# A change to a kernel

A Trainium2 kernel in raw Bass. Each change is traced through the code before it is run; then its result is given, and at the end why.

## The inputs

From the reference program:

~~~python
D_MODEL = 1024
BATCH = 1
SEQ = 512
DEPTH = 2
CHUNK = 64
Q_BLOCK = 128
N_A_LAYERS = DEPTH // 2
N_B_LAYERS = DEPTH - N_A_LAYERS
HEAD_DIM = 64
FOX_HEADS = D_MODEL // HEAD_DIM
DIFF_HEADS = D_MODEL // (2 * HEAD_DIM)
DIFF_V_DIM = 2 * HEAD_DIM
D_FF = 2816
CONV_WIDTH = 3
ROPE_THETA = 10000.0
LN_EPS = 1e-5
RMS_EPS = 1e-5
DN_ALPHA = (2 * DEPTH) ** 0.25
DN_BETA = (8 * DEPTH) ** -0.25
DEPTH_2 = 1
GRID_W = 64
N_Q_HEADS = 8
N_KV_HEADS = 2
Q_PER_KV = N_Q_HEADS // N_KV_HEADS
ATTN_WIDTH = N_Q_HEADS * HEAD_DIM
KV_WIDTH = N_KV_HEADS * HEAD_DIM
AXIAL_DIM = HEAD_DIM // 2
SSD_D_INNER = D_MODEL
SSD_HEADDIM = 64
SSD_HEADS = SSD_D_INNER // SSD_HEADDIM
SSD_GROUPS = 2
SSD_HEADS_PER_GROUP = SSD_HEADS // SSD_GROUPS
SSD_STATE = 128
CONV_K = 5
CHUNK_2 = 128
CONV_CH = SSD_D_INNER + 2 * SSD_GROUPS * SSD_STATE
N_BRANCH = 2
D_FF_2 = ((8 * D_MODEL // 3 + 255) // 256) * 256
EPS = 1e-6
D_IN_PROJ = sum(IN_SPLITS)
_drawn_inputs = setup_inputs
def setup_inputs(seed=0):
    out = dict(first_inputs(seed))
    for name, value in second_inputs(seed + 1).items():
        if name != "x":
            out[name + "_2"] = value
    return out
def setup_inputs(seed=0):
    import zlib
    import numpy as np
    out = dict(_drawn_inputs(seed))
    spreads = {}
    factors = {'b_subln_g': 7.14,
     'ffn_conv_b': 3.825,
     'q_norm_2': 8.0,
     'k_norm_2': 8.0,
     'conv_b_2': 3.475}
    for name, (base, spread) in spreads.items():
        noise = np.random.default_rng([zlib.crc32(name.encode()), seed]).standard_normal(out[name].shape)
        drawn = base * np.exp(spread * noise) if base else spread * noise
        out[name] = __import__('jax').numpy.asarray(drawn.astype(out[name].dtype))
    for name, factor in factors.items():
        out[name] = (out[name] * factor).astype(out[name].dtype)
    return out
~~~

## The kernel

This version passes the check below. Parts that the changes do not touch are left out, as marked.

~~~python
import math
import numpy as np
import concourse.bass as bass
from concourse import mybir
F32 = mybir.dt.float32
F32R = mybir.dt.float32r
BF16 = mybir.dt.bfloat16
ALU = mybir.AluOpType
ACT = mybir.ActivationFunctionType
AX = mybir.AxisListType.X
S = 512
D = 1024
FF = 22
K = 1024
# ... lines 15 to 69 left out
def unit_places():
    at, out = 0, {}
# ... lines 72 to 76 left out
def small_table():
# ... lines 78 to 85 left out
    at, out = 0, {}
# ... lines 87 to 96 left out
    blk = np.kron(np.eye(2), np.full((64, 64), 1.0 / 64)).astype(np.float32)
# ... lines 98 to 111 left out
    fp = np.concatenate([ident, upper, lower, mean, blk, ones] + tabs, 1).astype(np.float32)
    masks = np.concatenate([np.eye(128), causal, chunk] + [mf] * 4 + [mb] * 4, 1).astype(np.float32)
    return fp, masks
# ... lines 115 to 123 stand in the diff
    "cst": (("ca", 1), ("cd", 1)),
    "hi": (("hi", 1),),
# ... lines 126 to 134 left out
    "fl": (("flip", 1),),
    "ft": (("pth", 1), ("ptl", 1)),
    "tu": (("turn", 1), ("oh", 1), ("ol", 1)),
# ... lines 138 to 152 left out
    "dr1": (("rotd", 1), ("rots", 1)),
    "dr2": (("rotp", 1),),
# ... lines 155 to 160 left out
    "dfl": (("flip", 1),),
# ... lines 162 to 167 left out
    "cqe": (("csq", 1), ("cqe", 1)),
    "cvev": (("vev", 1), ("cdt", 1)),
    "cp1": (("csm", 1), ("cst1", 1), ("crs", 1)),
# ... lines 171 to 177 stand in the diff
    "cx1": (("cxi", 1),),
    "cxh": (("cxa", 1),),
    "cxm": (("cxm", 1),),
    "cxt": (("turn", 1), ("cxo", 1)),
# ... lines 182 to 195 left out
    "yt": (("turn", 1), ("ytd", 1), ("yh", 1), ("yl", 1)),
    "cye": (("cye", 1),),
}
class Tile:
    def __init__(self, parts, c, w, bank, src, chunk=None):
        self.parts, self.c, self.w, self.bank, self.src, self.chunk = parts, c, w, bank, src, chunk
        self.free, self.incs, self.first_x, self.first_w, self.full = None, set(), {}, {}, None
class Agenda:
    def __init__(self):
        self.steps, self.tiles, self.order, self.bank_of, self.free_of = [], [], [], {}, {}
        self.unit_end, self.count, self.tile_of, self.high_of = {}, {}, {}, {}
    def number(self):
        total = {}
        for step in self.steps:
            for name, n in raised(step, self.tiles):
                total[name] = total.get(name, 0) + n
# ... lines 212 to 217 stand in the diff
    k = step[0]
    if k == "lo":
# ... lines 220 to 230 left out
    if k == "cfl":
        return (("flip", 1), ("pta" if step[2] % 4 else "ptd", 1))
    if k == "va":
        return (("pv", 1),) + ((("oh", 1), ("ol", 1)) if step[2] == 3 else ())
    if k == "cva":
        return (("pv", 1),) + ((("o", 1),) if step[2] == 3 else ())
    if k == "dva":
        return (("pv", 1),)
    if k == "acc":
        _, n, j, mean = step
# ... lines 241 to 247 left out
def staggered(items, stages, lags):
    for n in range(len(items) + lags[-1]):
        for s in reversed(range(len(stages))):
            if 0 <= n - lags[s] < len(items):
                yield from stages[s](items[n - lags[s]])
# ... lines 253 to 274 left out
def agenda():
    ag = Agenda()
    steps, tiles, order = ag.steps, ag.tiles, ag.order
    places, _ = unit_places()
    sequence = unit_sequence()
    freed = [None] * 8
# ... lines 281 to 284 left out
    beside = [None, 0.0, 0.0]
    chore_due = [0.0]
    chores, together_chores = [], []
    seen = set()
    def put(*step):
        steps.append(step)
        return step
    def at_bank(step, bank):
        ag.bank_of[step] = bank
        ag.free_of[step] = freed[bank]
# ... lines 295 to 314 left out
    def alongside(gen, rate):
        beside[0], beside[1], beside[2] = gen, rate, 0.0
# ... lines 317 to 327 left out
    def until(cond):
        while not cond():
            chore()
            next(beside[0], None)
# ... lines 332 to 337 left out
        beside[0] = None
# ... lines 339 to 392 left out
    def lin_fm(key, src, widths=(128, 128), together=False, before=None, evac=None):
        banks = [pick() for _ in widths]
        i, t0 = take(key), len(tiles)
        made = [(i, k) for k in range(places[key][1])]
        for j, w in enumerate(widths):
            tiles.append(Tile(made, sum(widths[:j]), w, banks[j], src))
        if together:
            for kk in range(len(made)):
                if before is not None:
                    before(kk)
                step_of_two(t0, kk)
                tick()
                tick()
            if evac is not None:
                evac(0, t0)
                evac(1, t0 + 1)
            return [t0, t0 + 1]
        for j in range(len(widths)):
            for kk in range(len(made)):
                step_of("mm", t0 + j, kk)
                tick()
            if evac is not None:
                evac(j, t0 + j)
        return list(range(t0, t0 + len(widths)))
    def lin_begun(key, src):
# ... lines 418 to 420 left out
        ts = lin_fm(key, src, together=True, before=reached)
# ... lines 422 to 465 left out
        freed[6] = ("srs", ("stat2", n, mean))
# ... lines 467 to 497 left out
        freed[6] = ("rps", put("rps", n))
        known[0] = True
    def residual(n, j, t):
        freed[tiles[t].bank] = ("res", put("res", n, j, t))
        accumulate(n, j, True)
    def fox():
# ... lines 504 to 527 left out
        def scores(it):
# ... lines 529 to 550 left out
        def flip(it):
# ... lines 552 to 556 left out
        def values(it):
# ... lines 558 to 577 left out
        alongside(rounds([(h, i) for h in range(16) for i in range(4)], [flip, scores, power, diag, taken, values], LAGF), RATES[0])
        for kind, i in [("q", 1), ("q", 2), ("v", 1), ("q", 3), ("q", 4), ("v", 2), ("q", 5), ("q", 6), ("v", 3), ("q", 7)]:
# ... lines 580 to 587 left out
        beside[1] = RATES[5]
        return lin_begun(("ao", 0), "aO")
    def attn_out(name, src, n, begun=None):
# ... lines 591 to 594 left out
    def ffn_up(lay):
        waiting, scaled = [], [lay != "2"]
# ... lines 597 to 612 left out
    def diff():
        units, sent, done, cut = {"q": 0, "v": 0}, [0], [0], [0, 0]
        turns, held = {"fl": 0, "sc": 0}, set()
# ... lines 616 to 648 left out
        def scores(it):
# ... lines 650 to 667 left out
        def flip(it):
# ... lines 669 to 697 left out
        def values(it):
# ... lines 699 to 703 left out
            if kb == 3:
                freed[7] = ("dob", put("dob", h))
                done[0] = h + 1
                chores.append(sums(h))
# ... lines 708 to 714 left out
        alongside(rounds([(h, i) for h in range(8) for i in range(4)], [flip, scores, power, shares, mix, taken, values], LAGD), RATES[1])
        for kind, i in [("q", 2), ("v", 1), ("q", 3), ("q", 4), ("q", 5), ("q", 6), ("v", 2), ("q", 7), ("v", 3)]:
            if kind == "q":
                qkunit(i)
            else:
                if i >= 2:
                    until(lambda: done[0] >= 2 * i - 2)
                vunit(i)
        beside[1] = RATES[6]
# ... lines 724 to 730 stand in the diff
            left()
        def left():
            while scaled[0] and waiting:
# ... lines 734 to 770 stand in the diff
            freed[b] = ("exp", s)
            yield
        def flip(it):
            s, b = ("cfl",) + it, 4 + it[1] % 2
            at_bank(s, b)
            put(*s)
# ... lines 777 to 782 stand in the diff
            if it[1] == 3:
                freed[7] = ("o", s)
            yield
        def turn(it):
            h, i = it
            if h % 2 and i == 3:
                s = ("tu", h // 2)
                at_bank(s, 6)
                put(*s)
                freed[6] = ("ol", s)
# ... lines 793 to 826 stand in the diff
        qk_units(("cq", 1), 2)
        until(lambda: scaled[0])
        left()
        lin["banks"] = [0, 1]
        lin["n"] = 0
        def evac(c, t):
# ... lines 833 to 839 stand in the diff
        for dr in range(2):
            s = ("rf", dr)
            at_bank(s, 4 + dr)
            put(*s)
            freed[4 + dr] = ("srfd", s)
        for g in range(2):
            s = ("cb", g)
            at_bank(s, 6)
# ... lines 848 to 852 left out
        def head(h):
            for dr in range(2):
                at_bank(("sh", h, dr), 2 + dr + 2 * (h % 2))
# ... lines 856 to 959 left out
def program(nc, xT, wall, small, cfp, cmask, outT):
    ag = agenda()
    places, _ = unit_places()
    sm, nsm = small_table()
    SEM = {n: nc.alloc_semaphore(name=f"s_{n}") for n in sorted({name for name, _ in ag.count})}
    s_raw = [nc.alloc_semaphore(name=f"raw{i}_in") for i in range(2)]
    s_x = [nc.alloc_semaphore(name=f"x{q}_in") for q in range(4)]
    s_rot = [nc.alloc_semaphore(name=f"rot{x}_in") for x in range(2)]
    s_in, s_tab, s_sm, s_out = (nc.alloc_semaphore(name=n) for n in ("in_const", "in_tables", "in_small", "out_done"))
    s_av, s_vv, s_gv = (nc.alloc_semaphore(name=n) for n in ("own_act", "own_dve", "own_pool"))
    def when(name, *step):
        return SEM[name], ag.count[name, step]
    def when_(mark):
        return when(mark[0], *mark[1])
    def sb(name, n, dt, off, parts=128):
        return nc.alloc_sbuf_tensor_at(name, [parts, n], dt, offset=FIRST + off)
    FP = sb("FP", 3200, F32, 0)
# ... lines 977 to 979 left out
    TN = sb("TN", 128, F32, base)
    LAMT = sb("LAMT", 64, F32, base + 512)
    NEGC = sb("NEGC", 32, F32, base + 768)
# ... lines 983 to 990 left out
    R0 = base + 32 * K
    XF = sb("XF", 4096, F32, 120 * K)
    MKF = sb("MKF", 1408, F32, 170 * K)
    PS = [nc.alloc_psum_tensor(f"PS{i}", [128, 512], F32) for i in range(8)]
    IDN, UPP, LOW, MEAN, BLK, ONE = (FP[:, 128 * i:128 * i + 128] for i in range(6))
    ONE512 = FP[:, 640:1152]
    COSA, SINA, COSB, SINB = (FP[:, 1152 + 512 * i:1664 + 512 * i] for i in range(4))
    IDB, CAUS, CHNK = (MK[:, 128 * i:128 * i + 128] for i in range(3))
    MF, MB = MK[:, 384:896], MK[:, 896:1408]
    EPS5, EPS6 = NEGC[:, 0:1], NEGC[:, 1:2]
# ... lines 1001 to 1003 left out
    def col(name, j=0, n=1):
        a = sm[name][0]
        return SM[:, a + j:a + j + n]
    def blk(t, j, w=512):
        return t[:, w * j:w * j + w]
# ... lines 1009 to 1034 left out
    UT["2"] = FP[:, 1152:3200]
    RPS = sb("RPS", 512, F32, R0 + 107 * K)
    XR = sb("XR", 4096, F32, R0)
    o = R0 + 16 * K
    cOTH, cOTL = sb("cOTH", 2048, F32R, o), sb("cOTL", 2048, F32R, o + 8 * K)
    DT, ADT, ACS, NAC, EAC, TOT, DSD, CD = (
        sb(n, 128, F32, o + 16 * K + 512 * i)
        for i, n in enumerate(("cDT", "cADT", "cACS", "cNAC", "cEAC", "cTOT", "cDSD", "cCD")))
    EA, SS = sb("cEA", 32, F32, o + 20 * K), sb("cSS", 32, F32, o + 20 * K + 128)
    E0 = o + 20 * K + 256
    cQ = sb("cQ", 2560, F32, E0)
# ... lines 1046 to 1049 left out
    cROT = sb("cROT", 2560, F32, E0 + 28 * K)
    cST = sb("cST", 128, F32, E0 + 38 * K)
    cMX, cNM, cSU, cRC = (cST[:, 32 * i:32 * i + 32] for i in range(4))
    SQ5 = [blk(cOT, n) for n in range(4)] + [blk(cP, 0)]
# ... lines 1054 to 1061 stand in the diff
    EM = sb("cEM", 2048, F32, E0 + 24 * K)
    XD = sb("cXD", 1024, F32, E0 + 32 * K)
    XW = sb("cXW", 1024, F32, o2 + 28 * K)
    YT = sb("cYT", 512, F32, E0 + 36 * K)
    PRV = FP[:, 1152:3200]
    SG = FP[:, 1152:3200]
# ... lines 1068 to 1072 left out
    for n, off in (("a0", R0), ("f0", R0 + 88 * K), ("a1", R0), ("f1", R0 + 88 * K), ("c0", R0 + 40 * K),
                   ("m", yo), ("p", yo + 14 * K)):
        NORM[n] = {b: sb(f"{b}_{n}", 512, F32, off + 2 * K * i) for i, b in enumerate(("SQ", "A1", "A2", "MS", "RS", "T1", "T2"))}
        NORM[n]["Y"] = XR if n in ("c0", "p") else YH
    NORM["f"] = {n: FP[:, 1152 + 512 * i:1664 + 512 * i] for i, n in enumerate(("SQ", "A1", "A2", "MS"))}
# ... lines 1078 to 1081 left out
    whole = {}
# ... lines 1083 to 1094 left out
    def hi_cut(i, p):
        _, kt, n = places[ag.order[i]]
# ... lines 1097 to 1099 left out
    def sync(e):
        def load_raw(i):
# ... lines 1102 to 1107 left out
            src = wall[off:off + 128 * kt * n].rearrange("(p n) -> p n", p=128)
            e.dma_start(RAW[i % 2][:, 0:kt * n], src).then_inc(s_raw[i % 2], 16)
        def rotate(h):
            for x in range(2):
                e.wait_ge(*when("qev", *whole["dqe", h, x]))
                if h:
                    e.wait_ge(*when("rotp", "dr2", h - 1, x))
# ... lines 1115 to 1122 left out
        e.dma_start(FP[:, 0:1152], cfp[:, 0:1152]).then_inc(s_in, 16)
        e.dma_start(MKF[:, :], cmask).then_inc(s_in, 16)
        for i in range(2, len(ag.order)):
# ... lines 1126 to 1128 left out
            if ag.order[i] == ("up0", 4):
                e.wait_ge(*when("mx", "sc", 15, 3))
                e.wait_ge(*when("flip", "fl", 15, 3))
                e.dma_start(FP[:, 1152:3200], cfp[:, 1152:3200]).then_inc(s_tab, 16)
# ... lines 1133 to 1136 left out
    def tensor(e):
        def mm(out, a, b, start=True, stop=True):
            return e.matmul(out, a, b, start=start, stop=stop)
        for step in ag.steps:
# ... lines 1141 to 1239 left out
            elif kind == "sc":
                h, i = a
                if i == 0:
                    if h % 2 == 0:
                        e.wait_ge(*when("ql", *whole["qeq", h // 2]))
                        e.wait_ge(*when("kl", *whole["qek", h // 2]))
# ... lines 1246 to 1252 left out
            elif kind == "fl":
# ... lines 1254 to 1258 left out
                m.then_inc(SEM["flip"], 1)
            elif kind == "va":
                h, kb = a
                if kb == 0:
                    e.wait_ge(*when("ptl", "ft", h, 3))
                    if h % 4 == 0:
                        e.wait_ge(*when("vl", *whole["avs", h // 4, 3]))
# ... lines 1266 to 1271 left out
                mm(o, aVL[:, v:v + 128], ph, False, kb == 3).then_inc(SEM["pv"], 1)
            elif kind == "tu":
                j, = a
                e.wait_ge(*when("o", "cva", 2 * j + 1, 3))
                for c in range(4):
                    m = e.transpose(PS[bank][:, 128 * c:128 * c + 128], cOT[:, 512 * c + 128 * j:512 * c + 128 * j + 128], IDN)
                m.then_inc(SEM["turn"], 1)
# ... lines 1279 to 1298 left out
            elif kind == "dfl":
# ... lines 1300 to 1304 left out
                m.then_inc(SEM["flip"], 1)
            elif kind == "dva":
                h, kb = a
                if kb == 0:
                    e.wait_ge(*when("ptl", "dft", h, 3))
                    if h % 2 == 0:
                        e.wait_ge(*when("vl", *whole["bvs", h // 2, 3]))
# ... lines 1312 to 1317 left out
                mm(o, bVL[:, v:v + 128], ph, False, kb == 3).then_inc(SEM["pv"], 1)
            elif kind == "dsum":
                h, = a
                e.wait_ge(*when("dsq", "dob", h))
                for c in range(4):
                    m = mm(PS[bank][:, c:c + 1], bSQ[:, 512 * h + 128 * c:512 * h + 128 * c + 128], ONE[:, 0:1])
                m.then_inc(SEM["dss"], 1)
            elif kind == "dno":
                h, h0, h1 = a
                e.wait_ge(*when("dsr", "dsq", h0, h1))
                for c in range(4):
# ... lines 1329 to 1359 stand in the diff
                h, i = a
                e.wait_ge(*when("exp", "csc", h, i))
# ... lines 1362 to 1364 left out
                m.then_inc(SEM["flip"], 1)
            elif kind == "cva":
                h, i = a
                e.wait_ge(*when("pta" if i % 4 else "ptd", "cfl", h, i))
                if h == 0 and i == 0:
                    e.wait_ge(*when("vev", *whole["cvev", 3]))
# ... lines 1371 to 1374 left out
                m.then_inc(SEM["pv"], 1)
            elif kind == "cxt":
                j, = a
                e.wait_ge(*when("cxm", "cxm", j))
                src = blk(CVT, j % 2) if j < 8 else blk(BC, j - 8)
                for c in range(4):
                    m = e.transpose(PS[bank][:, 128 * c:128 * c + 128], src[:, 128 * c:128 * c + 128], IDN)
                m.then_inc(SEM["turn"], 1)
            elif kind == "rf":
                dr, = a
                e.wait_ge(*when("cacd", "cacs"))
# ... lines 1386 to 1421 left out
            elif kind == "sp":
# ... lines 1423 to 1425 left out
                e.wait_ge(*when("cxo", "cxt", 9))
                mm(PS[bank][:, :], BT[:, 256 * c + 128 * g:256 * c + 128 * g + 128], blk(XW, dr)).then_inc(SEM["sst"], 1)
            elif kind == "yt":
# ... lines 1429 to 1432 left out
                m.then_inc(SEM["turn"], 1)
    def scalar(e):
        act = e.activation
        av = 0
        for step in ag.steps:
# ... lines 1438 to 1491 left out
            elif kind == "xv" and a[0] == "p":
                _, j = a
# ... lines 1494 to 1593 left out
            elif kind == "va" and a[1] == 3:
                h, kb = a
                r = slice(64 * (h % 2), 64 * (h % 2) + 64)
                e.wait_ge(*when("pv", *step))
                act(blk(aOH, h // 2)[r, :], PS[bank][r, :], ACT.Copy).then_inc(SEM["oh"], 1)
            elif kind == "bvs":
                i, c, t = a
                e.wait_ge(*when_(ag.tiles[t].full))
                if i > 1:
                    e.wait_ge(*when("pv", "dva", 2 * i - 3, 3))
                v = 1024 * (i % 2) + 256 * c
                act(bVH[:, v:v + 256], PS[ag.tiles[t].bank][:, 0:256], ACT.Copy).then_inc(SEM["vh"], 1)
            elif kind == "tu":
                j, = a
                e.wait_ge(*when("turn", *step))
# ... lines 1609 to 1623 left out
            elif kind == "dcq":
                h, = a
                e.wait_ge(*when("rotp", "dr2", h, 0))
# ... lines 1627 to 1634 left out
            elif kind == "dck":
                h, = a
                e.wait_ge(*when("rotp", "dr2", h, 1))
# ... lines 1638 to 1642 left out
            elif kind == "dex":
# ... lines 1644 to 1646 left out
                if n > 3:
                    e.wait_ge(*when("flip", "dfl", h - 1, i))
# ... lines 1649 to 1656 left out
            elif kind == "dft":
                h, i = a
                e.wait_ge(*when("flip", "dfl", h, i))
                if h > 1 and i == 0:
                    e.wait_ge(*when("pv", "dva", h - 2, 3))
# ... lines 1662 to 1664 left out
            elif kind == "dob":
                h, = a
                e.wait_ge(*when("pv", "dva", h, 3))
                act(blk(bOT, h), PS[7][:, :], ACT.Copy).then_inc(SEM["dob"], 1)
            elif kind == "dsq":
# ... lines 1670 to 1672 left out
                act(ms, ms, ACT.Sqrt, bias=EPS5, scale=1.0 / 128).then_inc(SEM["dsa"], 1)
# ... lines 1674 to 1677 left out
            elif kind == "cqe":
                n, t = a
                e.wait_ge(*when("cqe", *step))
                act(SQ5[n], blk(cQ, n), ACT.Square).then_inc(SEM["csq"], 1)
            elif kind == "cvev":
                c, t = a
                if c == 0:
                    e.wait_ge(*when("rct", "rps", "c0"))
# ... lines 1686 to 1701 stand in the diff
                    act(rot[64:96, :], src[96:128, :], ACT.Copy)
                    act(rot[96:128, :], src[64:96, :], ACT.Copy).then_inc(SEM["rota"], 1)
            elif kind == "cdt":
                e.wait_ge(*when("cdt", *whole["cvev", 3]))
                act(ADT[:, :], DT[:, :], ACT.Abs).then_inc(s_av, 1)
                av += 1
                e.wait_ge(s_av, av)
                act(ADT[:, :], ADT[:, :], ACT.Exp, scale=-1.0).then_inc(s_av, 1)
                av += 1
                e.wait_ge(s_av, av)
                act(ADT[:, :], ADT[:, :], ACT.Ln, bias=1.0)
                act(EA[:, :], col("alog", 0, 32), ACT.Exp).then_inc(SEM["cda"], 1)
            elif kind == "cacs":
                e.wait_ge(*when("cacd", *step))
                act(DSD[:, :], DSD[:, :], ACT.Exp)
                act(EAC[:, :], ACS[:, :], ACT.Exp)
# ... lines 1718 to 1741 stand in the diff
                if j == 0:
# ... lines 1743 to 1749 stand in the diff
                if j > 1:
                    e.wait_ge(*when("cxm", "cxm", j - 2))
                act(blk(CTH, j % 2), blk(CVT, j % 2), ACT.Tanh).then_inc(SEM["cxa"], 1)
            elif kind == "cxt":
                j, = a
                e.wait_ge(*when("turn", *step))
                dst = by4(XS[:, :])[:, :, 128 * j:128 * j + 128] if j < 8 else by4(BT[:, :])[:, :, 128 * (j - 8):128 * (j - 8) + 128]
                act(dst, by4(PS[bank][:, :]), ACT.Copy).then_inc(SEM["cxo"], 1)
            elif kind == "rf":
# ... lines 1759 to 1761 left out
                act(r[0:32, :], IDN[0:32, 64:65].to_broadcast([32, 512]), ACT.Copy).then_inc(s_av, 1)
# ... lines 1763 to 1775 left out
            elif kind == "cze":
                i, c, t = a
                e.wait_ge(*when_(ag.tiles[t].full))
                if (i, c) > (0, 1):
                    e.wait_ge(*when("czd", *whole["cze", i - (c < 2), (c + 2) % 4]))
                act(XW[:, 512 * (c % 2):512 * (c % 2) + 256], PS[ag.tiles[t].bank][:, 0:256], ACT.Tanh, scale=RCH[:, c:c + 1]).then_inc(SEM["cza"], 1)
            elif kind == "yn":
                e.wait_ge(*when("czy", *whole["cze", 3, 3]))
# ... lines 1784 to 1788 left out
                act(SS[:, 4:8], SS[:, 0:4], ACT.Sqrt, bias=EPS6, scale=0.25 / D).then_inc(SEM["yna"], 1)
# ... lines 1790 to 1802 left out
    def vector(e):
# ... lines 1804 to 1806 left out
        for step in ag.steps:
# ... lines 1808 to 1839 left out
            elif kind == "acc" and a[1] == 7 and a[2]:
                n, j, _ = a
# ... lines 1842 to 1881 left out
            elif kind == "acc" and a[0] in ("c0", "p") and 0 < a[1] < 7:
                n, j, _ = a
# ... lines 1884 to 1926 left out
            elif kind == "ue2":
# ... lines 1928 to 1932 left out
                if j > 1:
                    e.wait_ge(*when("hl", *whole["ue2", lay, j - 2]))
                for x, t, name in ((g, t0, "ug"), (v, t1, "uv")):
                    e.wait_ge(*when_(ag.tiles[t].full))
                    e.tensor_tensor(x, PS[ag.tiles[t].bank][:, :], RPS[:, :], ALU.mult).then_inc(SEM[name], 1)
# ... lines 1938 to 1942 left out
            elif kind == "fz0":
# ... lines 1944 to 1946 left out
                e.tensor_scalar(aFZ[:, 0:512], PS[ag.tiles[t].bank][0:16, :], col("bf")[0:16, :], None, ALU.add).then_inc(SEM["gd"], 1)
# ... lines 1948 to 1987 left out
            elif kind == "sc":
# ... lines 1989 to 1994 left out
                if n > 3:
                    e.wait_ge(*when("flip", "fl", h - 1, i))
# ... lines 1997 to 2001 left out
            elif kind == "dg":
# ... lines 2003 to 2005 left out
                e.reciprocal(aRC[:, n:n + 1], aSU[:, n:n + 1]).then_inc(SEM["rec"], 1)
# ... lines 2007 to 2012 left out
            elif kind == "va" and a[1] == 3:
                h, kb = a
                r = slice(64 * (h % 2), 64 * (h % 2) + 64)
                e.wait_ge(*when("oh", *step))
# ... lines 2017 to 2025 stand in the diff
                e.tensor_tensor(by4(cOT[:, :])[:, :, 64 * h:64 * h + 64], by4(PS[bank][:, 0:256]),
                                rc.unsqueeze(2).to_broadcast([128, 4, 64]), ALU.mult).then_inc(SEM["o"], 1)
# ... lines 2028 to 2036 left out
            elif kind == "lam":
                lt = TN[:, 64:128]
                for i in range(2):
                    e.wait_ge(s_vv, vv)
                    e.tensor_tensor(lt, col("lam", 128 * i, 64), col("lam", 128 * i + 64, 64), ALU.mult).then_inc(s_vv, 1)
# ... lines 2042 to 2053 left out
                e.tensor_scalar(LAMT[:, 8:9], col("subln"), 1.0 - LAM_INIT, None, ALU.mult).then_inc(SEM["lamd"], 1)
            elif kind == "dr1":
# ... lines 2056 to 2059 left out
                e.tensor_tensor(q, q, COSA, ALU.mult).then_inc(SEM["rotd"], 1)
# ... lines 2061 to 2088 left out
            elif kind == "drc":
# ... lines 2090 to 2092 left out
                e.reciprocal(bRC[:, c:c + 2], bSU[:, c:c + 2]).then_inc(SEM["rec"], 1)
# ... lines 2094 to 2110 left out
            elif kind == "dsq":
# ... lines 2112 to 2114 left out
                e.reciprocal(ms, ms).then_inc(SEM["dsr"], 1)
# ... lines 2116 to 2126 left out
            elif kind == "cqe":
# ... lines 2128 to 2131 left out
                e.tensor_tensor(blk(cQ, n), PS[ag.tiles[t].bank][:, :], RPS[:, :], ALU.mult).then_inc(SEM["cqe"], 1)
            elif kind == "cvev":
                c, t = a
                e.wait_ge(*when("vev", *step))
# ... lines 2136 to 2143 stand in the diff
                n, = a
                q = blk(cQ, n)
                e.wait_ge(*when("csp", *step))
                e.wait_ge(*when("cqe", *whole["cqe", n]))
                e.scalar_tensor_tensor(out=q, in0=q, scalar=col("kn" if n == 4 else "qn"), in1=PS[bank][:, :],
                                       op0=ALU.mult, op1=ALU.mult).then_inc(SEM["cqn"], 1)
# ... lines 2150 to 2161 stand in the diff
                e.tensor_tensor(DT[:, :], DT[:, :], ADT[:, :], ALU.add).then_inc(s_vv, 1)
                vv += 1
                e.wait_ge(s_vv, vv)
                e.tensor_tensor(v3(ADT), v3(DT), EA[:, :].unsqueeze(1).to_broadcast([128, 4, 32]), ALU.mult).then_inc(s_vv, 1)
                vv += 1
                e.wait_ge(s_vv, vv)
# ... lines 2168 to 2175 stand in the diff
                e.tensor_tensor(DSD[:, :], TOT[:, :], ACS[:, :], ALU.subtract).then_inc(SEM["cacd"], 1)
                e.wait_ge(*when("cae", *step))
# ... lines 2178 to 2184 stand in the diff
                e.wait_ge(s_vv, vv)
# ... lines 2186 to 2195 stand in the diff
                y, s = blk(CVT, j % 2), t - 2
                oa, ob = max(0, -s), 512 - max(0, s)
                if t == 0:
                    e.wait_ge(*when("cxi", "cx1", j))
                else:
                    e.wait_ge(s_vv, own[j])
                m = e.scalar_tensor_tensor(out=y[:, oa:ob], in0=CU[j % 2][:, oa + s:ob + s], scalar=col(f"sw{t}", j),
                                           in1=y[:, oa:ob], op0=ALU.mult, op1=ALU.add)
                if t == 4:
                    m.then_inc(SEM["cxd"], 1)
# ... lines 2206 to 2209 left out
            elif kind == "cxm":
                j, = a
                y = blk(CVT, j % 2)
# ... lines 2213 to 2241 left out
            elif kind == "so":
# ... lines 2243 to 2247 left out
                e.tensor_tensor(by8(YT[:, :]), by8(PS[bank][:, :]), sc.unsqueeze(2).to_broadcast([128, 8, 64]), ALU.mult).then_inc(SEM["sod"], 1)
# ... lines 2249 to 2279 left out
            elif kind == "yn":
                e.wait_ge(*when("yna", *step))
                e.reciprocal(SS[:, 8:12], SS[:, 4:8]).then_inc(s_vv, 1)
# ... lines 2283 to 2288 left out
            elif kind in ("mga", "mgs"):
# ... lines 2290 to 2292 left out
                if i > 0:
                    e.wait_ge(*when("mxl", *whole["mps", i - 1, j]))
                e.tensor_tensor(SG[:, x:x + 512], PS[ag.tiles[t].bank][:, :], RPS[:, :], ALU.mult).then_inc(SEM["mgr"], 1)
            elif kind == "mpa":
# ... lines 2297 to 2299 left out
                e.wait_ge(*when("mga", *whole["mga", i, j]))
                e.tensor_tensor(x, x, PS[ag.tiles[t].bank][:, :], ALU.mult).then_inc(SEM["mpa"], 1)
            elif kind == "mps":
# ... lines 2303 to 2305 left out
                e.wait_ge(*when("mgs", *whole["mgs", i, j]))
# ... lines 2307 to 2309 left out
            elif kind == "yt":
                j, = a
                e.wait_ge(*when("turn", *step))
                if j > 1:
                    e.wait_ge(*when("yh", "yt", j - 2))
                e.tensor_scalar(blk(TT, j % 2), PS[bank][:, :], col("ssdn", j), None, ALU.mult).then_inc(SEM["ytd"], 1)
                e.wait_ge(*when("yh", *step))
                diff(blk(YTL, j), blk(TT, j % 2), blk(YTH, j)).then_inc(SEM["yl"], 1)
    def gpsimd(e):
# ... lines 2319 to 2321 left out
        for step in ag.steps:
# ... lines 2323 to 2348 left out
                e.tensor_tensor(blk(YH, j), NORM[n]["MS"][:, :], blk(YH, j), ALU.subtract).then_inc(SEM["lm"], 1)
            elif kind == "cxe":
# ... lines 2351 to 2357 stand in the diff
                g, v = UT[lay][:, u:u + 512], UT[lay][:, u + 512:u + 1024]
                e.wait_ge(*when("us", *step))
# ... lines 2360 to 2366 left out
            elif kind == "dr1":
                h, x = a
                rot = blk(bROT, x)
                e.wait_ge(s_tab, 16)
                e.wait_ge(s_rot[x], 64 * (h + 1))
                e.tensor_tensor(rot, rot, SINA, ALU.mult).then_inc(SEM["rots"], 1)
            elif kind == "dr2":
                h, x = a
                e.wait_ge(*when("rotd", "dr1", h, x))
                e.wait_ge(*when("rots", "dr1", h, x))
                e.tensor_tensor(blk(bTQ, x), blk(bTQ, x), blk(bROT, x), ALU.add).then_inc(SEM["rotp"], 1)
# ... lines 2378 to 2385 left out
            elif kind == "dob":
                h, = a
# ... lines 2388 to 2394 stand in the diff
                gv += 1
                turned_at[a] = gv
            elif kind == "cr3":
# ... lines 2398 to 2404 stand in the diff
                src, dst = (t[:, 1024 * c:1024 * c + 1024].rearrange("p (h n) -> p h n", h=16) for t in (XS, Y))
                if c == 0:
                    e.wait_ge(*when("cxo", "cxt", 7))
                    e.wait_ge(*when("turn", "tu", 3))
                e.tensor_tensor(dst, src, col("dskip", 0, 16).unsqueeze(2).to_broadcast([128, 16, 64]), ALU.mult).then_inc(SEM["sy0"], 1)
# ... lines 2410 to 2416 stand in the diff
                for dr in range(2):
                    x = XD[:, 512 * (h % 2) + 256 * dr:512 * (h % 2) + 256 * dr + 256]
                    dt = by4(DT[:, :])[:, :, 16 * dr + h:16 * dr + h + 1]
                    e.tensor_tensor(by4(x), xs, dt.to_broadcast([128, 4, 64]), ALU.mult).then_inc(SEM["sxd"], 1)
            elif kind == "sw":
# ... lines 2422 to 2426 left out
                else:
                    e.wait_ge(*when("cdec", "cacs"))
                    e.wait_ge(*when("cxm", "cxm", 11))
                    e.wait_ge(*when("cxo", "cxt", 7))
                m = e.tensor_tensor(by8(blk(XW, dr)), by8(XS[:, 1024 * c + 512 * g:1024 * c + 512 * g + 512]),
                                    DSD[:, r:r + 8].unsqueeze(2).to_broadcast([128, 8, 64]), ALU.mult)
# ... lines 2433 to 2446 left out
    with nc.Block() as block:
        @block.sync
        def _(e):
            sync(e)
        @block.tensor
        def _(e):
            tensor(e)
        @block.scalar
        def _(e):
            scalar(e)
        @block.vector
        def _(e):
            vector(e)
        @block.gpsimd
        def _(e):
# ... lines 2462 to 2480 left out
    def put(name, v, rep=False):
        o, n = sm[name]
        v = np.asarray(v)
        small[:, o:o + n] = np.broadcast_to(v.reshape(1, n), (128, n)) if rep else v.reshape(n, 128).T
# ... lines 2485 to 2517 left out
~~~

## The check

Each version is built for the chip and then run in the instruction-level simulator with its race detector on. The run must end, and the outputs must be finite and agree with the reference within bounds. A version can fail by a data race, a semaphore race, a deadlock, NaN or inf, wrong values, a read of memory that it has not written, or a refusal by the build. The simulator fills memory that was never written with NaN and refuses most reads of bytes that still belong to an earlier tile.

## Change 1, to the kernel above

~~~diff
--- before.py
+++ after.py
@@ -115,9 +115,11 @@
 LAGF = (4, 0, 1, 2, 5, 10)
 LAGS = (0, 2, 3, 5)
 LAGD = (4, 0, 1, 2, 3, 5, 10)
-RATES = (0.37, 0.18, 1.15, 0.36, 1.0, 0.9, 0.9)
+RATES = (0.37, 0.18, 1.35, 0.36, 1.0, 0.9, 0.9)
 AHEAD = 5
-SLOW = 2
+HEADS = (0, 4, 1, 5, 2, 6, 3, 7)
+ROPED = (0, 4, 1, 2, 3)
+GROUPS = ((0, 4, 1), (2, 3))
 PACE = 2
 RAISES = {
     "xs": (("xh", 1), ("xl", 1)),
@@ -171,7 +173,8 @@
     "cp2": (("csp", 1), ("cqn", 1)),
     "cr2": (("rota", 1), ("rotd", 1)),
     "cr3": (("rotp", 1),),
-    "cdt": (("cda", 1), ("cdd", 1)),
+    "cdt": (("cda", 1),),
+    "cdt2": (("cdd", 1),),
     "cacs": (("cap", 1), ("cacd", 1), ("cae", 1), ("cdec", 1)),
     "csc": (("qk", 1), ("mx", 1), ("exp", 1)),
     "cxe": (("cxe", 1), ("cxr", 1)),
@@ -212,6 +215,10 @@
                 self.count[name, step] = total[name]
 def adder(j):
     return "n1d" if j in (0, 4) else "n1p"
+def place(h, i):
+    return 4 * HEADS.index(h) + i
+def item_at(n):
+    return HEADS[n // 4], n % 4
 def low_part(i, p):
     return "lop" if p % 2 or unit_sequence()[i][0] in ("aqk", "av", "bqk", "bv") else "lod"
 def raised(step, tiles):
@@ -724,7 +731,7 @@
         return lin_begun(("bo", 0), "bO")
     def second():
         squared, turned_q, converted = [False] * 5, [False] * 5, [False]
-        turns, waiting, scaled = [], [], [False]
+        waiting, scaled, summed = [], [False], [False, False]
         def qk_units(key, n0, widths=(128, 128), together=False):
             for j, t in enumerate(lin_fm(key, "X", widths=widths, together=together)):
                 waiting.append((n0 + j, t))
@@ -734,37 +741,52 @@
                 n, t = waiting.pop(0)
                 freed[tiles[t].bank] = ("cqe", put("cqe", n, t))
                 squared[n] = True
-        def prep():
-            for n in (0, 1, 4, 2, 3):
-                while not squared[n]:
-                    yield
-                b, s = 5 + n % 2, ("cp1", n)
-                at_bank(s, b)
-                put(*s)
-                freed[b] = ("cst1", s)
+        def squares(g):
+            while not all(squared[n] for n in GROUPS[g]):
                 yield
-                s = ("cp2", n)
-                at_bank(s, b)
-                put(*s)
-                freed[b] = ("cqn", s)
+            s = ("cp1", g)
+            at_bank(s, 6)
+            put(*s)
+            freed[6] = ("cst1", s)
+            yield
+            yield
+            yield
+            summed[g] = True
+        def factors(n):
+            while not summed[n in GROUPS[1]]:
                 yield
-                put("cr1", n)
-                yield
-                put("cr2", n)
-                yield
-                put("cr3", n)
-                turned_q[n] = True
-                yield
+            s, b = ("cp2", n), 5 + ROPED.index(n) % 2
+            at_bank(s, b)
+            put(*s)
+            freed[b] = ("cqn", s)
+            yield
+        def exchange(n):
+            put("cr1", n)
+            yield
+            put("cr2", n)
+            yield
+        def rotated(n):
+            put("cr3", n)
+            turned_q[n] = True
+            yield
+        def decays():
             while not converted[0]:
                 yield
+            for _ in range(4):
+                yield
             put("cdt")
-            yield
+            for _ in range(8):
+                yield
+            put("cdt2")
+            for _ in range(3):
+                yield
             s = ("cacs",)
-            at_bank(s, 5)
+            at_bank(s, 6)
             put(*s)
-            freed[5] = ("cacd", s)
-            yield
+            freed[6] = ("cacd", s)
         def scores(it):
+            while not (turned_q[it[0] % 4] and turned_q[4]):
+                yield
             s, b = ("csc",) + it, 2 + it[1] % 2
             at_bank(s, b)
             put(*s)
@@ -777,6 +799,8 @@
             freed[b] = ("pta" if it[1] % 4 else "ptd", s)
             yield
         def values(it):
+            while not converted[0]:
+                yield
             s = ("cva",) + it
             at_bank(s, 7)
             put(*s)
@@ -793,34 +817,28 @@
                 ready["cO", h // 2] = ("ol", s)
                 yield
         def attention():
-            for _ in prep():
-                for _ in range(SLOW):
-                    yield
-            yield from staggered([(h, i) for h in range(8) for i in range(4)], [scores, flip, values, turn], LAGS)
+            yield from staggered([item_at(n) for n in range(32)], [scores, flip, values, turn], LAGS)
         def xconv(j):
             put("cx1", j)
             yield
             for t in (0, 1, 3, 4):
                 put("cxs", j, t)
                 yield
+                if t == 1 and 0 < j < 11:
+                    s = ("cxt", j - 1)
+                    at_bank(s, 6)
+                    put(*s)
+                    freed[6] = ("cxo", s)
             put("cxh", j)
             yield
             put("cxm", j)
-            if j < 10:
-                turns.append(j)
         def xbc(i):
-            ts = lin_fm(("cx", i), "X")
-            until(lambda: all(turned_q))
-            while turns:
-                s = ("cxt", turns.pop(0))
-                at_bank(s, 6)
-                put(*s)
-                freed[6] = ("cxo", s)
-            for jj, t in enumerate(ts):
+            for jj, t in enumerate(lin_fm(("cx", i), "X")):
                 freed[tiles[t].bank] = ("cxe", put("cxe", 2 * i + jj, t))
                 chores.append(xconv(2 * i + jj))
         put("half")
-        alongside(attention(), RATES[4])
+        alongside(attention(), RATES[2])
+        together_chores.extend((squares(0), squares(1), staggered(ROPED, [factors, exchange, rotated], (0, 1, 2)), decays()))
         qk_units(("cq", 0), 0, together=True)
         chores.append(deviation("c0", scaled))
         qk_units(("ck", 0), 4, (128,))
@@ -833,7 +851,6 @@
             return ("cdt", put("cvev", c, t))
         lin_tm(("cv", 0), "X", evac)
         converted[0] = True
-        beside[1] = RATES[2]
         for i in range(6):
             xbc(i)
         drain()
@@ -1054,8 +1071,8 @@
     o2 = E0 + 38 * K + 512
     BC, BT = sb("cBC", 2048, F32, o2), sb("cBT", 1024, F32, o2 + 8 * K)
     XS, CVT = sb("cXS", 4096, F32, o2 + 12 * K), sb("cCVT", 1024, F32, o2 + 28 * K)
-    CTH = FP[:, 1152:2176]
-    CU = [FP[:, 2176:2688], FP[:, 2688:3200]]
+    CTH = sb("cCTH", 1024, F32, R0 + 109 * K)
+    CU = [sb(f"cCU{i}", 512, F32, R0 + 113 * K + 2 * K * i) for i in range(2)]
     Y = sb("cY", 4096, F32, E0)
     CB = sb("cCB", 1024, F32, E0 + 16 * K)
     RF = sb("cRF", 1024, F32R, E0 + 20 * K, 48)
@@ -1329,31 +1346,33 @@
                     m = mm(PS[bank][:, 128 * c:128 * c + 128], bMS[:, 4 * h + c:4 * h + c + 1].to_broadcast([128, 128]), IDN)
                 m.then_inc(SEM["dbc"], 1)
             elif kind == "cp1":
-                n, = a
-                e.wait_ge(*when("csq", *whole["cqe", n]))
-                for c in range(4):
-                    m = mm(PS[bank][:, 2 * c:2 * c + 2], SQ5[n][:, 128 * c:128 * c + 128], BLK[:, 0:65:64])
+                for n in GROUPS[a[0]]:
+                    e.wait_ge(*when("csq", *whole["cqe", n]))
+                    for c in range(4):
+                        u = 8 * ROPED.index(n) + 2 * c
+                        m = mm(PS[bank][:, u:u + 2], SQ5[n][:, 128 * c:128 * c + 128], BLK[:, 0:65:64])
                 m.then_inc(SEM["csm"], 1)
             elif kind == "cp2":
                 n, = a
-                e.wait_ge(*when("crs", "cp1", n))
+                e.wait_ge(*when("crs", "cp1", int(n in GROUPS[1])))
                 for c in range(4):
                     for i in range(2):
-                        r = TN[:, 48 + 8 * n + 2 * c + i:49 + 8 * n + 2 * c + i].to_broadcast([128, 64])
+                        u = 48 + 8 * ROPED.index(n) + 2 * c + i
+                        r = TN[:, u:u + 1].to_broadcast([128, 64])
                         m = mm(PS[bank][64 * i:64 * i + 64, 128 * c:128 * c + 128], r, IDN)
                 m.then_inc(SEM["csp"], 1)
             elif kind == "cacs":
-                e.wait_ge(*when("cdd", "cdt"))
+                e.wait_ge(*when("cdd", "cdt2"))
                 for c in range(4):
-                    mm(PS[5][:, 32 * c:32 * c + 16], UPP, ADT[:, 32 * c:32 * c + 16])
-                    mm(PS[5][:, 32 * c + 16:32 * c + 32], LOW, ADT[:, 32 * c + 16:32 * c + 32])
+                    mm(PS[bank][:, 32 * c:32 * c + 16], UPP, ADT[:, 32 * c:32 * c + 16])
+                    mm(PS[bank][:, 32 * c + 16:32 * c + 32], LOW, ADT[:, 32 * c + 16:32 * c + 32])
                 for c in range(4):
-                    m = mm(PS[5][:, 128 + 32 * c:160 + 32 * c], ONE, ADT[:, 32 * c:32 * c + 32])
+                    m = mm(PS[bank][:, 128 + 32 * c:160 + 32 * c], ONE, ADT[:, 32 * c:32 * c + 32])
                 m.then_inc(SEM["cap"], 1)
             elif kind == "csc":
                 h, i = a
                 if i == 0:
-                    e.wait_ge(*when("rotp", "cr3", h % 4 if h else 4))
+                    e.wait_ge(*when("rotp", "cr3", h % 4 or 4))
                 r = slice(64 * (h // 4), 64 * (h // 4) + 64)
                 mm(PS[bank][:, :], cQ[r, 512 * (h % 4) + 128 * i:512 * (h % 4) + 128 * i + 128], cQ[r, 2048:2560]).then_inc(SEM["qk"], 1)
             elif kind == "cfl":
@@ -1686,16 +1705,17 @@
                 e.wait_ge(*when_(ag.tiles[t].full))
                 act(blk(cV, c, 128), PS[ag.tiles[t].bank][:, 0:128], ACT.Copy, scale=RCT[:, c:c + 1]).then_inc(SEM["vev"], 1)
             elif kind == "cp1":
-                n, = a
+                u, v = (0, 24) if a[0] == 0 else (24, 40)
                 e.wait_ge(*when("csm", *step))
-                act(TN[:, 48 + 8 * n:56 + 8 * n], PS[bank][:, 0:8], ACT.Sqrt, bias=EPS6).then_inc(SEM["cst1"], 1)
+                act(TN[:, 48 + u:48 + v], PS[bank][:, u:v], ACT.Sqrt, bias=EPS6).then_inc(SEM["cst1"], 1)
             elif kind in ("cr1", "cr2"):
                 n, = a
-                rot, src = blk(cROT, 2 * (n % 2)), blk(cQ, n)
+                at = ROPED.index(n)
+                rot, src = blk(cROT, 2 * (at % 2)), blk(cQ, n)
                 if kind == "cr1":
                     e.wait_ge(*when("cqn", "cp2", n))
-                    if n in (4, 2, 3):
-                        e.wait_ge(*when("rotp", "cr3", {4: 0, 2: 4, 3: 1}[n]))
+                    if at > 1:
+                        e.wait_ge(*when("rotp", "cr3", ROPED[at - 2]))
                     act(rot[0:32, :], src[32:64, :], ACT.Copy)
                     act(rot[32:64, :], src[0:32, :], ACT.Copy)
                 else:
@@ -1718,24 +1738,25 @@
                 act(CD[:, :], TOT[:, :], ACT.Exp).then_inc(SEM["cae"], 1)
             elif kind == "csc":
                 h, i = a
-                n = 4 * h + i
+                n = place(h, i)
                 e.wait_ge(*when("mx", *step))
                 if n > 1:
-                    e.wait_ge(*when("flip", "cfl", (n - 2) // 4, (n - 2) % 4))
+                    e.wait_ge(*when("flip", "cfl", *item_at(n - 2)))
                 act(blk(cP, n % 2), PS[bank][:, :], ACT.Exp, bias=cNM[:, n:n + 1], scale=0.125,
                     accum_out=cSU[:, n:n + 1]).then_inc(SEM["exp"], 1)
             elif kind == "cfl" and a[1] % 4:
                 h, i = a
-                n = 4 * h + i
+                n = place(h, i)
                 e.wait_ge(*when("flip", *step))
                 if n > 1:
-                    e.wait_ge(*when("pv", "cva", (n - 2) // 4, (n - 2) % 4))
+                    e.wait_ge(*when("pv", "cva", *item_at(n - 2)))
                 act(blk(cPT, n % 2), PS[bank][:, :], ACT.Copy).then_inc(SEM["pta"], 1)
             elif kind == "cxe":
                 j, t = a
                 e.wait_ge(*when_(ag.tiles[t].full))
-                e.wait_ge(*(when("cxd", "cxs", j - 2, 4) if j > 1 else when("rotp", "cr3", 3)))
-                act(CU[j % 2], PS[ag.tiles[t].bank][:, :], ACT.Copy).then_inc(SEM["cxe"], 1)
+                if j > 1:
+                    e.wait_ge(*when("cxd", "cxs", j - 2, 4))
+                act(CU[j % 2][:, :], PS[ag.tiles[t].bank][:, :], ACT.Copy).then_inc(SEM["cxe"], 1)
             elif kind == "cx1":
                 j, = a
                 e.wait_ge(*when("cxr", *whole["cxe", j]))
@@ -1743,7 +1764,7 @@
                     e.wait_ge(*when("half", "half"))
                 if j > 1:
                     e.wait_ge(*(when("turn", "cxt", j - 2) if j < 10 else when("cxm", "cxm", j - 2)))
-                act(blk(CVT, j % 2), CU[j % 2], ACT.Identity, bias=col("sb", j), scale=col("sw2", j)).then_inc(SEM["cxi"], 1)
+                act(blk(CVT, j % 2), CU[j % 2][:, :], ACT.Identity, bias=col("sb", j), scale=col("sw2", j)).then_inc(SEM["cxi"], 1)
             elif kind == "cxh":
                 j, = a
                 e.wait_ge(*when("cxd", "cxs", j, 4))
@@ -2017,9 +2038,10 @@
                 diff(blk(aOL, h // 2)[r, :], PS[bank][r, :], blk(aOH, h // 2)[r, :]).then_inc(SEM["ol"], 1)
             elif kind == "cva" and a[1] == 3:
                 h, i = a
-                rc = cRC[:, 4 * h:4 * h + 4]
+                n = place(h, 0)
+                rc = cRC[:, n:n + 4]
                 e.wait_ge(*when("exp", "csc", h, 3))
-                e.reciprocal(rc, cSU[:, 4 * h:4 * h + 4]).then_inc(s_vv, 1)
+                e.reciprocal(rc, cSU[:, n:n + 4]).then_inc(s_vv, 1)
                 vv += 1
                 e.wait_ge(s_vv, vv)
                 e.wait_ge(*when("pv", *step))
@@ -2136,8 +2158,7 @@
                 e.scalar_tensor_tensor(out=blk(DT, c, 32), in0=PS[ag.tiles[t].bank][:, 128:160], scalar=RCT[:, c:c + 1],
                                        in1=col("dtb", 0, 32), op0=ALU.mult, op1=ALU.add).then_inc(SEM["cdt"], 1)
             elif kind == "cp1":
-                n, = a
-                rs = TN[:, 48 + 8 * n:56 + 8 * n]
+                rs = TN[:, 48:72] if a[0] == 0 else TN[:, 72:88]
                 e.wait_ge(*when("cst1", *step))
                 e.reciprocal(rs, rs).then_inc(SEM["crs"], 1)
             elif kind == "cp2":
@@ -2150,12 +2171,13 @@
             elif kind == "cr2":
                 n, = a
                 e.wait_ge(*when("cqn", "cp2", n))
-                if n in (4, 2, 3):
-                    e.wait_ge(*when("rotp", "cr3", {4: 0, 2: 4, 3: 1}[n]))
-                e.tensor_tensor(blk(cROT, 2 * (n % 2) + 1), blk(cQ, n), COSB, ALU.mult).then_inc(SEM["rotd"], 1)
-            elif kind == "cdt":
+                at = ROPED.index(n)
+                if at > 1:
+                    e.wait_ge(*when("rotp", "cr3", ROPED[at - 2]))
+                e.tensor_tensor(blk(cROT, 2 * (at % 2) + 1), blk(cQ, n), COSB, ALU.mult).then_inc(SEM["rotd"], 1)
+            elif kind == "cdt2":
                 v3 = lambda t: t[:, :].rearrange("p (c n) -> p c n", c=4)
-                e.wait_ge(*when("cda", *step))
+                e.wait_ge(*when("cda", "cdt"))
                 e.tensor_scalar(DT[:, :], DT[:, :], 0.0, None, ALU.max).then_inc(s_vv, 1)
                 vv += 1
                 e.wait_ge(s_vv, vv)
@@ -2168,8 +2190,8 @@
                 e.tensor_scalar(ADT[:, :], ADT[:, :], -1.0, None, ALU.mult).then_inc(SEM["cdd"], 1)
             elif kind == "cacs":
                 e.wait_ge(*when("cap", *step))
-                e.tensor_copy(ACS[:, :], PS[5][:, 0:128])
-                e.tensor_copy(TOT[:, :], PS[5][:, 128:256]).then_inc(s_vv, 1)
+                e.tensor_copy(ACS[:, :], PS[bank][:, 0:128])
+                e.tensor_copy(TOT[:, :], PS[bank][:, 128:256]).then_inc(s_vv, 1)
                 vv += 1
                 e.wait_ge(s_vv, vv)
                 e.tensor_scalar(NAC[:, :], ACS[:, :], -1.0, None, ALU.mult)
@@ -2178,7 +2200,7 @@
                 e.tensor_tensor(DSD[:, :], DSD[:, :], DT[:, :], ALU.mult).then_inc(SEM["cdec"], 1)
             elif kind == "csc":
                 h, i = a
-                n = 4 * h + i
+                n = place(h, i)
                 e.wait_ge(*when("qk", *step))
                 e.tensor_reduce(cMX[:, n:n + 1], PS[bank][:, :], AX, ALU.max).then_inc(s_vv, 1)
                 vv += 1
@@ -2186,10 +2208,10 @@
                 e.tensor_scalar(cNM[:, n:n + 1], cMX[:, n:n + 1], -0.125, None, ALU.mult).then_inc(SEM["mx"], 1)
             elif kind == "cfl" and a[1] % 4 == 0:
                 h, i = a
-                n = 4 * h + i
+                n = place(h, i)
                 e.wait_ge(*when("flip", *step))
                 if n > 1:
-                    e.wait_ge(*when("pv", "cva", (n - 2) // 4, (n - 2) % 4))
+                    e.wait_ge(*when("pv", "cva", *item_at(n - 2)))
                 e.tensor_copy(blk(cPT, n % 2), PS[bank][:, :]).then_inc(SEM["ptd"], 1)
             elif kind == "cxs":
                 j, t = a
@@ -2351,7 +2373,7 @@
                 j, t = a
                 e.wait_ge(*when("rps", "rps", "c0"))
                 e.wait_ge(*when("cxe", *step))
-                e.tensor_tensor(CU[j % 2], CU[j % 2], RPS[:, :], ALU.mult).then_inc(SEM["cxr"], 1)
+                e.tensor_tensor(CU[j % 2][:, :], CU[j % 2][:, :], RPS[:, :], ALU.mult).then_inc(SEM["cxr"], 1)
             elif kind == "ue":
                 lay, j, t0, t1 = a
                 u = 1024 * (j % 2)
@@ -2388,7 +2410,7 @@
                 e.wait_ge(*when("dob", *step))
                 e.tensor_tensor(blk(bSQ, h), blk(bOT, h), blk(bOT, h), ALU.mult).then_inc(SEM["dsq"], 1)
             elif kind == "cr2":
-                rot = blk(cROT, 2 * (a[0] % 2))
+                rot = blk(cROT, 2 * (ROPED.index(a[0]) % 2))
                 e.wait_ge(s_tab, 16)
                 e.wait_ge(*when("rota", *step))
                 e.tensor_tensor(rot, rot, SINB, ALU.mult).then_inc(s_gv, 1)
@@ -2398,7 +2420,7 @@
                 n, = a
                 e.wait_ge(*when("rotd", "cr2", n))
                 e.wait_ge(s_gv, turned_at[a])
-                u = 2 * (n % 2)
+                u = 2 * (ROPED.index(n) % 2)
                 e.tensor_tensor(blk(cQ, n), blk(cROT, u + 1), blk(cROT, u), ALU.add).then_inc(SEM["rotp"], 1)
             elif kind == "y0":
                 c, = a
@@ -2410,7 +2432,7 @@
             elif kind == "sh":
                 h, = a
                 if h == 0:
-                    e.wait_ge(*when("cdd", "cdt"))
+                    e.wait_ge(*when("cdd", "cdt2"))
                 if h > 1:
                     e.wait_ge(*when("sy", "sy", h - 2))
                 xs = by4(XS[:, :])[:, :, 64 * h:64 * h + 64]
~~~

### Trace

1. The diff, hunk by hunk.
 - Constants: `RATES[2]` becomes 1.35. `HEADS`, `ROPED` and `GROUPS` are added and `SLOW` is dropped.
 - `RAISES`: `cdt` keeps `cda`, and the new `cdt2` raises `cdd`.
 - `place` and `item_at` map the new head order.
 - `prep` is split into `squares`, `factors`, `exchange`, `rotated` and `decays`. Banks 5 and 6 are used, and `cacs` moves from bank 5 to 6.
 - `scores` gates on rotations, and `values` on `converted`.
 - `cxt` moves from `xbc` into `xconv`, on bank 6.
 - `CTH` and `CU` move from FP to R0+109K through R0+117K.
 - PE, ACT, DVE and Pool handlers for `cp1`, `cp2`, `cacs`, `csc`, `cfl`, `cva`, `cr1`, `cr2`, `cr3`, `cxe`, `cx1`, `cdt2` and `sh` are reindexed.

2. Batched `cp1`. On PE, `u = 8 * ROPED.index(n) + 2 * c`. Group 0 (n = 0, 4, 1; positions 0, 1, 2) fills columns 0 to 23, and group 1 (n = 2, 3; positions 3, 4) fills 24 to 39. ACT takes `(0, 24)` or `(24, 40)` into TN 48:72 or 72:88. DVE takes reciprocals over exactly those ranges. `cp2` reads `48 + 8 * ROPED.index(n) + 2 * c + i`, at most 48+32+6+1 = 87, and waits `crs` of `int(n in GROUPS[1])`, the right group. Every column read was written.

3. Bank 6 is now shared by `cp1`, `cp2` for positions 1 and 3, `cacs`, `cxt` and `tu`. Could two holders overlap? Each site runs `at_bank`, `put` and `freed[...] =` with no yield between, so every holder records its predecessor's last reader: `cst1`, `cqn`, `cacd`, `cxo` or `ol`. The c0 statistics also use bank 6 and end with `freed[6] = ("rps", put("rps", n))` before `known[0] = True`. `squares` waits on `squared`, which `left` sets only when `scaled[0]` holds. The statistics are therefore over, and the chain is unbroken.

4. Bank 5 alternates between `cp2` positions 0, 2, 4 and odd `cfl`. Both use the same pattern, `freed[5]` being `cqn` or `pta`. Flips use bank `4 + it[1] % 2`, and odd i raises `pta`, matching the mark.

5. Rotation order. `staggered(ROPED, [factors, exchange, rotated], (0, 1, 2))` gives, at trip 2: rotated(0), exchange(4), factors(1). At trip 3: rotated(4), exchange(1), factors(2). At the last trip, 6: rotated(3). The `cr1` and `cr2` waits on `ROPED[at - 2]` for at = 2 (n = 1) want `cr3` of 0, put at trip 2, before exchange(1) at trip 3. cROT pairs are `2 * (at % 2)` on ACT, DVE and Pool alike. Pool's in-place product is covered by `turned_at`, and its cQ write follows `rotd` and `rota`. No reuse escapes its wait.

6. Score waits. `rotp` counts are 0→1, 4→2, 1→3, 2→4, 3→5. The PE wait `h % 4 or 4` gives 2 for h = 0 and 4, 3 for h = 1 and 5, 5 for h = 3 and 7. Each count covers both the query block and the key block 4. The build gate on `turned_q` puts these steps first.

7. Head order in the softmax. n = `place(h, i)`: (0,0) is 0, (4,0) is 4, (5,2) is 14, (7,3) is 31. `item_at(n - 2)` inverts it: n = 4 gives (0, 2). Columns stay below 32 in each cST part. The PE lines of `cfl` and `cva` that choose cP and cPT halves are partly left out; the half has parity i % 2 under either numbering. The reciprocal reads cSU n to n+3 after `exp` of (h, 3), which are the columns that ACT wrote.

8. Does `tu` read a finished pair? Heads run 0, 4, 1, 5, 2, 6, 3, 7. `tu` 0 follows head 1 and waits for `o` count 3; `tu` 2 follows head 5 with count 4; `tu` 1 follows head 3 with count 7; `tu` 3 is last with 8. Each covers both heads of its pair. `y0` waits on `turn` of `tu` 3, still the last of the four.

9. Aliases exposed by earlier scores. `SQ5[4]` is `blk(cP, 0)`, overwritten by the first exponential; that needs `qk`, hence `rotp` of 4, hence `crs` of group 0, after its squares were read. `SQ5[2]` and `SQ5[3]` are blocks of cOT, and `cva` (0,3) writes 64 columns in all four blocks. Could group 1 still be unread? `cqe` 2 and 3 are put by `left()` before the whole `cv` product, and `values` waits for `converted`. `squares(1)` is eligible throughout that product. Given that it was put earlier, the DVE write waits for a later PE matmul, and the Trainium skill's TensorE page says matmuls start and complete in program order. The chore pacing lines are left out, so a small residue remains.

10. The `cdt` split. ACT raises `cda` in `cdt`; DVE in `cdt2` waits `when("cda", "cdt")` before overwriting DT, which ACT had read. PE and Pool now wait `cdd` under `cdt2`. `cacs` writes `PS[bank]` columns 0 to 255, DVE copies them and waits on `s_vv` before raising `cacd`, so bank 6 is released after both copies. A left-out user of the old name cannot be checked.

11. Moved CU and CTH. CVT ends at R0+106K+768, and RPS occupies R0+107K to 109K. CTH takes 109K to 113K, CU 113K to 117K. No printed second-block tensor overlaps. The removed wait on `rotp` of `cr3` 3 protected COSB and SINB, which lay exactly under the old CU; the new place needs none. For j = 0 and 1, ACT waits for the tile's `full`, meaning matmuls on X, made after the earlier block's work. Later writers PRV and SG of FP now follow COSB and SINB reads instead: these feed `rotp`, then scores, then attention, which `y0` awaits through `tu` 3. The exact PRV waits are left out. The top of SBUF depends on `base`, left out too, so no total can be formed.

12. `cxt` in `xconv`. For j = 1 to 10 it puts `cxt` 0 to 9, all ten. `cx1` j = 2 waits `turn` of `cxt` 0, put in `xconv(1)`; j = 9 waits `cxt` 7, put in `xconv(8)`; j = 10 and 11 wait `cxm` instead. With chores taken in order, no wait looks ahead. `sp` awaits `cxo` of `cxt` 9, put before `drain()` ends. `cxe` j waits `cxs` (j-2, 4), and `xconv` has the same number of yields as before, so the pacing is not slowed there.

13. Could scores land on banks 2 or 3 while a projection holds them? `cq` 1 is emitted before `lin["banks"] = [0, 1]`; the earlier bank list is left out. Scores need the sums, factors and rotations of n = 0 and 4 after `scaled[0]`, a chain of well over ten yields, and `until(lambda: scaled[0])` suggests scaling usually arrives later than those tiles. Nothing printed shows a collision.

14. Weighing: all printed counts, columns, banks and reuse waits agree. The riskiest new access is the `cva` write to cOT over `SQ5[2]` and `SQ5[3]`, closed by the `converted` gate in `values` and the `pv` wait. Residual doubt lies in space, early bank choice and chore pacing. A pass is forecast.

Verdict before the run: it passes the check (chance of passing: 71 in 100).

### Result

The version passed the check.

## Why change 1 passed

A near version read memory that it had not written, or went out of bounds:

~~~text
RuntimeError: Attempt to read data for sbuf tensor cROT_122 (id: 79) accessed memory that's potentially conflicting with
  - HL1_99 (line 993, 
~~~

From that version to this one:

~~~diff
--- before.py
+++ after.py
@@ -761,11 +761,10 @@
             freed[b] = ("cqn", s)
             yield
-        def turn_1(n):
+        def exchange(n):
             put("cr1", n)
             yield
-        def turn_2(n):
             put("cr2", n)
             yield
-        def turn_3(n):
+        def rotated(n):
             put("cr3", n)
             turned_q[n] = True
@@ -840,5 +839,5 @@
         put("half")
         alongside(attention(), RATES[2])
-        together_chores.extend((squares(0), squares(1), staggered(ROPED, [factors, turn_1, turn_2, turn_3], (0, 1, 1, 2)), decays()))
+        together_chores.extend((squares(0), squares(1), staggered(ROPED, [factors, exchange, rotated], (0, 1, 2)), decays()))
         qk_units(("cq", 0), 0, together=True)
         chores.append(deviation("c0", scaled))
~~~

The risky place is the rope exchange, where two agenda steps fill one cROT block but only the second signals. On ACT, `cr1` waits for `cqn` and for the buffer's previous `rotp`, then copies rows 0 to 63 and raises nothing. `cr2` has no wait of its own; it copies rows 64 to 127 and raises `rota`. Pool waits for the tables (`s_tab`) and for `rota` before `e.tensor_tensor(rot, rot, SINB, ALU.mult)`, which reads all 128 rows; of the two, only `rota` concerns the copies. So `rota` covers the whole block only if `cr1` precedes `cr2` on ACT, whose queue the Trainium skill calls strict FIFO on its PSUM page.

The passing version keeps this inside one stage: `exchange` does `put("cr1", n)`, yields, then `put("cr2", n)`.

The near version made them two stages, both with lag 1. `staggered` walks `reversed(range(len(stages)))`, so at trip 1 `turn_2(0)` runs before `turn_1(0)`, and `cr2` is put ahead of `cr1` for every item. `rota` then rises with rows 0 to 63 not yet copied. The message names cROT and bytes that may still be HL1's. The reading instruction is not printed there; Pool's product at n = 0 is the likely one. The deciding rule, signal order against put order, comes from the code.

On a chip. No chip run of this version is shown, and a pass in the simulator leaves that open.

The trace in hindsight. The forecast was right. Step 5 decided it only partly: its trips recount correctly, but it treats `exchange` as a unit and never says that `rota` depends on `cr1` coming before `cr2`.

Step 6 is false in "0→1, 4→2, 1→3, 2→4, 3→5": `dr2` raises `rotp` too, so eight heads with two each put 16 ahead, and on the printed lines the values are 17 to 21; the PE waits it gives as 2, 3 and 5 are likewise 18, 19 and 21. The order it relied on stands.

Step 13 is false in "well over ten yields": three in `squares` and eight in `staggered` up to `cr3` of 4 make eleven.

Steps 7, 9, 11, 12 and 13 rest partly on left-out lines: cP halves, chore pacing, `base`, chore order, early banks. The pass settles those doubts for this simulated run only.

To carry over. When agenda steps that jointly fill a buffer are split into or merged from stages of `staggered`, run the reversed stage order at equal lags and check that the step raising the semaphore is put last.
